# A change to a kernel

A Trainium2 kernel in Tile for eight cores. Each change is traced through the code before it is run; then its result is given, and at the end why.

## The inputs

From the reference program:

~~~python
D_MODEL = 2048
BATCH = 1
SEQ = 256
DEPTH = 1
D_MIX = D_MODEL
RET_HEADS = 4
RET_DK = 256
RET_DV = 256
RET_CHUNK = 128
ROPE_BASE = 10000.0
NSA_HEADS = 8
NSA_KV_GROUPS = 2
NSA_HPG = NSA_HEADS // NSA_KV_GROUPS
NSA_DH = 128
CMP_LEN = 32
CMP_STRIDE = 16
SEL_LEN = 64
SEL_TOPK = 16
SEL_Q_BLOCK = 64
WIN = 512
WIN_Q_BLOCK = 128
N_BRANCH = 3
REL_BUCKETS = 32
REL_MAX_DIST = 128
D_FF = 5632
EPS = 1e-6
NEG = -1e30
FORCE = 1e4
RET_W = RET_HEADS * RET_DV
NSA_W = NSA_HEADS * NSA_DH
KV_W = NSA_KV_GROUPS * NSA_DH
IN_SPLITS = [RET_HEADS * RET_DK, RET_HEADS * RET_DK, RET_W, RET_W, NSA_W,
             KV_W, KV_W, KV_W, KV_W, KV_W, KV_W, NSA_HEADS * N_BRANCH]
D_IN = sum(IN_SPLITS)
kernel_name = "hymba_retnet_nsa_macaron_block"
_drawn_inputs = setup_float32
def setup_float32(seed: int = 0) -> dict:
    key = jax.random.key(0)
    ks = jax.random.split(key, 24)
    f32 = jnp.float32
    def nrm(k, shape, scale):
        return jax.random.normal(k, shape, f32) * scale
    def gain(k, shape):
        return 1.0 + 0.05 * jax.random.normal(k, shape, f32)
    L, dh = CMP_LEN, NSA_DH
    return {
        "x": nrm(ks[0], (BATCH, SEQ, D_MODEL), 1.0),
        "ffn1_norm": gain(ks[1], (DEPTH, D_MODEL)),
        "ffn1_w1": nrm(ks[2], (DEPTH, D_MODEL, D_FF), D_MODEL ** -0.5),
        "ffn1_w3": nrm(ks[3], (DEPTH, D_MODEL, D_FF), D_MODEL ** -0.5),
        "ffn1_w2": nrm(ks[4], (DEPTH, D_FF, D_MODEL), D_FF ** -0.5),
        "mix_norm": gain(ks[5], (DEPTH, D_MODEL)),
        "w_in": nrm(ks[6], (DEPTH, D_MODEL, D_IN), D_MODEL ** -0.5),
        "ret_gn_gain": gain(ks[7], (DEPTH, RET_W)),
        "cmp_pe_k": nrm(ks[8], (DEPTH, L, dh), 0.1),
        "cmp_w1_k": nrm(ks[9], (DEPTH, L, dh, dh), (L * dh) ** -0.5),
        "cmp_w2_k": nrm(ks[10], (DEPTH, dh, dh), dh ** -0.5),
        "cmp_pe_v": nrm(ks[11], (DEPTH, L, dh), 0.1),
        "cmp_w1_v": nrm(ks[12], (DEPTH, L, dh, dh), (L * dh) ** -0.5),
        "cmp_w2_v": nrm(ks[13], (DEPTH, dh, dh), dh ** -0.5),
        "w_out": nrm(ks[14], (DEPTH, D_MIX, D_MODEL), D_MIX ** -0.5),
        "ffn2_norm": gain(ks[15], (DEPTH, D_MODEL)),
        "ffn2_w1": nrm(ks[16], (DEPTH, D_MODEL, D_FF), D_MODEL ** -0.5),
        "ffn2_w3": nrm(ks[17], (DEPTH, D_MODEL, D_FF), D_MODEL ** -0.5),
        "ffn2_w2": nrm(ks[18], (DEPTH, D_FF, D_MODEL), D_FF ** -0.5),
        "rel_bias": nrm(ks[19], (NSA_HEADS, REL_BUCKETS), 0.5),
        "final_norm": gain(ks[20], (D_MODEL,)),
    }
def setup_float32(seed=0):
    import zlib
    import numpy as np
    out = dict(_drawn_inputs(seed))
    spreads = {}
    factors = {'ret_gn_gain': 3.027, 'cmp_pe_k': 31.297, 'cmp_pe_v': 3.189, 'ffn2_norm': 3.023}
    for name, (base, spread) in spreads.items():
        noise = np.random.default_rng([zlib.crc32(name.encode()), seed]).standard_normal(out[name].shape)
        drawn = base * np.exp(spread * noise) if base else spread * noise
        out[name] = __import__('jax').numpy.asarray(drawn.astype(out[name].dtype))
    for name, factor in factors.items():
        out[name] = (out[name] * factor).astype(out[name].dtype)
    return out
def setup_inputs():
    return {k: jnp.asarray(v).astype(jnp.bfloat16) for k, v in setup_float32(0).items()}
~~~

## The kernel

This version passes the check below. Parts that the changes do not touch are left out, as marked.

~~~python
import numpy as np
import concourse.bass as bass
from concourse import mybir
BF = mybir.dt.bfloat16
F32 = mybir.dt.float32
I32 = mybir.dt.int32
ACT = mybir.ActivationFunctionType
OP = mybir.AluOpType
AX = mybir.AxisListType
AXES = ("core_a", "core_b", "hbm")
ALL = [list(range(8))]
EPS = 1e-6
NEG = -1e30
def input_shard_spec():
    col = (None, None, AXES)
    row = (None, AXES, None)
    return {
        "ffn1_w1": col, "ffn1_w3": col, "ffn1_w2": row,
        "ffn2_w1": col, "ffn2_w3": col, "ffn2_w2": row,
    }
def _bf16(a):
    import ml_dtypes
    return np.asarray(a, dtype=np.float32).astype(ml_dtypes.bfloat16)
def _bucket(n):
    n = np.maximum(n, 0)
    nf = np.maximum(n, 1).astype(np.float32)
    large = 16 + (np.log(nf / np.float32(16)) / np.float32(np.log(8.0)) * np.float32(16)).astype(np.int32)
    return np.where(n < 16, n, np.minimum(large, 31))
# ... lines 29 to 56 left out
FB = [(0, 128), (128, 128), (256, 128), (384, 64), (448, 128), (576, 128)]
W1O = [0, 128, 256, 384, 1152, 1280]
W3O = [768, 896, 1024, 448, 512, 640]
def kernel(tc, ins, outs):
    nc = tc.nc
    E = mybir.EngineType
    with tc.manual_schedule():
        _kernel(tc, ins, outs)
def _kernel(tc, ins, outs):
    nc = tc.nc
    V, S, G, T, Y = nc.vector, nc.scalar, nc.gpsimd, nc.tensor, nc.sync
    dr = {n: nc.inline_tensor(a, name="k_" + n) for n, a in _constants().items()}
    pid = nc.partition_id()
# ... lines 70 to 77 left out
    def load(out, in_, depth=None):
        depth = depth0[0] if depth is None else depth
        i = Y.dma_start(out=out, in_=in_)
        if depth and len(bulk) >= depth:
            tc.add_manual_dep(i.ins, bulk[-depth].ins.name, sync_dep, reason="bulk depth")
        if gate:
            tc.add_manual_dep(i.ins, gate.pop().ins.name, sync_dep, reason="behind an exchange")
        bulk.append(i)
    with tc.sbuf_pool(name="wt", bufs=1) as wp, tc.sbuf_pool(name="sb", bufs=1) as sb, \
            tc.sbuf_pool(name="tmp", bufs=3) as tp, tc.psum_pool(name="ps", bufs=1) as pp, \
            tc.tile_pool(name="dr", bufs=1, space=bass.MemoryType.DRAM) as dp:
        def ps_up(shape, dt=F32, name="up"):
            return pp.tile(shape, dt, tag="up", bufs=3, name=name)
        def ps_pg(shape, name="pg"):
            return pp.tile(shape, F32, tag="pg", bufs=1, name=name)
        def ps_pq(shape, name="pq"):
            return pp.tile(shape, F32, tag="pq", bufs=1, name=name)
        def ps_ms(shape, dt=F32, name="ms"):
            return pp.tile(shape, dt, tag="ms", bufs=3, name=name)
        def t1k(shape, dt, name):
            return tp.tile(shape, dt, tag="t1k", bufs=6, name=name)
        def t2k(shape, dt, name):
            return tp.tile(shape, dt, tag="t2k", bufs=2, name=name)
        def sends():
            return [sb.tile([128, 8, 16, 16], BF, tag=f"snd{t}", name=f"snd{t}") for t in range(2)]
        ident = sb.tile([128, 128], BF, name="ident")
        S.dma_start(out=ident[:], in_=dr["ident"][:, :])
        gains = sb.tile([64, 128], BF, name="gains")
        S.dma_start(out=gains[0:16, :], in_=ins["ffn1_norm"][0].rearrange("(k p) -> k p", p=128))
        S.preload_act_table(ACT.Silu)
        xn = [sb.tile([128, 2048], BF, tag=f"xn{t}", name=f"xn{t}") for t in range(2)]
        xg = sb.tile([128, 16, 256], BF, tag="xg", name="xg")
        def load_x(c):
            for t in range(2):
                load(xn[t][:, 1024 * c:1024 * c + 1024], ins["x"][0, 128 * t:128 * t + 128, 1024 * c:1024 * c + 1024])
        load_x(0)
        onesm = sb.tile([128, 128], BF, name="onesm")
        V.memset(onesm[:], 1.0 / 2048)
        for i, a in enumerate((ins["mix_norm"][0], ins["ffn2_norm"][0], ins["final_norm"])):
            G.dma_start(out=gains[16 * i + 16:16 * i + 32, :], in_=a.rearrange("(k p) -> k p", p=128))
        epsc = sb.tile([128, 1], F32, name="epsc")
        V.memset(epsc[:], EPS)
        rbT = sb.tile([33, 2], BF, name="rbT")
        V.memset(rbT[:], NEG)
        G.dma_start(out=rbT[0:32, :], in_=ins["rel_bias"][bass.ds(h4 * 2, 2), :].rearrange("h b -> b h"))
        oh = t1k([33, 384], BF, "oh")
        G.dma_start(out=oh[:], in_=dr["oh"][:, :])
        xrow = wp.tile([16, 2, 2048], BF, tag="wkv", name="xrow")
        w13 = {}
        w2 = {}
        def load_up(f, part, hook={}):
            if part == 0:
                w13[f] = wp.tile([128, 16, 1408], BF, tag="w13", name="w13")
            w = w13[f]
            s1 = ins[f"{f}_w1"][0].rearrange("(k p) f -> p k f", p=128)
            s3 = ins[f"{f}_w3"][0].rearrange("(k p) f -> p k f", p=128)
            for k, k1 in ((0, 1), (1, 4), (4, 6), (6, 8), (8, 12), (12, 16)) if part == 0 else ((0, 4), (4, 8), (8, 12), (12, 16)):
                ks = slice(k, k1)
                if k in hook:
                    hook[k]()
                if part == 0:
                    load(w[:, ks, 0:448], s1[:, ks, 0:448])
                    yield
                    load(w[:, ks, 768:1152], s3[:, ks, 0:384])
                    yield
                else:
                    load(w[:, ks, 448:768], s3[:, ks, 384:704])
                    yield
                    load(w[:, ks, 1152:1408], s1[:, ks, 448:704])
                    yield
        def alloc_dn(f):
            w2[f] = wp.tile([128, 6, 2048], BF, tag="w2", name="w2")
        def load_dn(f):
            w = w2[f]
            for c in range(0, 2048, 1024):
                for j, (o, n) in enumerate(FB):
                    load(w[0:n, j, c:c + 1024], ins[f"{f}_w2"][0, o:o + n, c:c + 1024])
        def run(*gens):
            for g in gens:
                for _ in g:
                    pass
        run(load_up("ffn1", 0, {4: lambda: load_x(1)}))
        load(xrow[:], ins["x"][0].rearrange("(t p) d -> p t d", t=2)[bass.ds(pid * 16, 16), :, :])
        run(load_up("ffn1", 1))
        alloc_dn("ffn1")
        load_dn("ffn1")
        G.memset(w2["ffn1"][64:128, 3, :], 0.0)
        cs = sb.tile([128, 3, 256], F32, name="cs")
        dec = sb.tile([128, 2, 128], F32, name="dec")
        rgain = sb.tile([128, 256], BF, name="rgain")
        rowv = sb.tile([128, 1], F32, name="rowv")
        def recv(tag, name, n=256):
            return [sb.tile([128, 8, n], BF, tag=f"{tag}{t}", name=f"{name}{t}") for t in range(2)]
        ra1, ga1, kvr = recv("ra", "ra1"), recv("ga", "ga1"), recv("kvr", "kvr", 192)
        ccs = []
        def send(dst, src, a2a):
            cc, i = ccs[-1]
            sem = cc.sems[i]
            ccs[-1][1] += 1
            if a2a:
                inc = cc.remote_dma_broadcast_einops(dst, src, remote_sem=sem, rearrange="R p S f -> S p R f")
            else:
                inc = cc.remote_dma_broadcast_einops(dst, src, remote_sem=sem, repeat="R p f -> S p R f")
            return lambda: cc.wait_inc(sem, inc, acquire=[dst])
        tick = sb.tile([1, 8], F32, name="tick")
        def fence():
            gate[:] = [G.memset(tick[:], 0.0)]
        def rsq(y, x, t):
            yi = y.bitcast(I32)
            V.tensor_scalar(out=yi, in0=x.bitcast(I32), scalar1=1, scalar2=None, op0=OP.logical_shift_right)
            V.tensor_scalar(out=yi, in0=yi, scalar1=-1, scalar2=0x5F3759DF, op0=OP.mult, op1=OP.add)
            for _ in range(3):
                V.tensor_tensor(out=t, in0=y, in1=y, op=OP.mult)
                V.scalar_tensor_tensor(out=t, in0=t, scalar=-0.5, in1=x, op0=OP.mult, op1=OP.mult)
                V.scalar_tensor_tensor(out=y, in0=t, scalar=1.5, in1=y, op0=OP.add, op1=OP.mult)
        def kv3(ap):
            return ap.rearrange("p (k n) -> p k n", k=16)
        def partial(j0s, lhs, rhs, snd, four=True):
            nj = len(j0s)
            banks = [(ps_pg if four and q == 3 else ps_up)([128, 4, 128], name=f"pd{q}") for q in range(4 if four else 3)]
            def mm(q, js):
                if q == len(banks):
                    banks.append(ps_up([128, 4, 128], name=f"pd{q}"))
                for b in range(4):
                    for j in js:
                        T.matmul(banks[q][:, b, :], lhs(j, 4 * q + b), rhs(j), start=(b == 0 and j == j0s[0]),
                                 stop=(j == j0s[-1]), skip_group_check=True)
            def ev(q):
                o = snd[:, :, 4 * q:4 * q + 4, :].rearrange("p r k n -> p k r n")
                i = banks[q][:].rearrange("p k (r n) -> p k r n", r=8)
                if q % 2 == 0:
                    V.tensor_copy(o, i)
                else:
                    S.activation(o, i, ACT.Copy)
            return mm, ev
        last, fold = [None], [None]
        def reduce_norm(t, rcv, res, half, g0, snd, transpose, newton, split=False):
            ps = ps_ms([128, 256])
            for s in range(8):
                last[0] = T.matmul(ps[:], ident[:], rcv[:, s, :], start=(s == 0), stop=(s == 7))
            V.scalar_tensor_tensor(out=res, in0=ps[:], scalar=half, in1=res, op0=OP.mult, op1=OP.add)
            sq = tp.tile([128, 16, 16], BF, tag="sq2", name="sq2", bufs=2)
            S.activation(sq[:], kv3(res), ACT.Square)
            gb_ = gcol[:, g0:g0 + 16].unsqueeze(2).to_broadcast([128, 16, 16])
            if transpose:
                y = tp.tile([128, 2, 16, 8], BF, tag="zf", name="zf", bufs=2)
                V.tensor_tensor(out=y[:].rearrange("p j n c -> p c j n"), in0=kv3(res).rearrange("p (c j) n -> p c j n", j=2),
                                in1=gb_.rearrange("p (c j) n -> p c j n", j=2), op=OP.mult)
            else:
                y = t1k([128, 16, 16], F32, "xgn")
                V.tensor_tensor(out=y[:], in0=kv3(res), in1=gb_, op=OP.mult)
            yield
            N = 1 if transpose else 16
            pst = ps_ms([128, N])
            if transpose:
                for k in range(0, 16, 8):
                    T.matmul(pst[:], sq[:, k:k + 8, :].rearrange("p k n -> p (k n)"), onesm[:, 0:1], start=(k == 0), stop=(k == 8))
                pcol = tp.tile([128, 1], F32, tag="pcol", name="pcol", bufs=2)
                V.tensor_copy(pcol[:], pst[:])
                pt = ps_ms([128, 2, 128], BF)
                for j in range(2):
                    T.transpose(pt[:, j, :], y[:, j].rearrange("p n c -> p (n c)"), ident[:])
                pst = ps_ms([128, 1])
                T.matmul(pst[:], fold[0][:], pcol[:], start=True, stop=True)
            else:
                for k in range(16):
                    T.matmul(pst[:], onesm[:], sq[:, k, :], start=(k == 0), stop=(k == 15))
            ms = tp.tile([128, 3, 16], F32, tag="msv", name="msv", bufs=2)
            if newton:
                V.tensor_scalar(out=ms[:, 0, 0:N], in0=pst[:], scalar1=EPS, scalar2=None, op0=OP.add)
                rsq(ms[:, 1, 0:N], ms[:, 0, 0:N], ms[:, 2, 0:N])
            else:
                S.activation(ms[:, 0, 0:N], pst[:], ACT.Ln, bias=epsc[:, 0:1])
                S.activation(ms[:, 1, 0:N], ms[:, 0, 0:N], ACT.Exp, scale=-0.5)
            if split:
                yield
            if transpose:
                V.tensor_scalar(out=snd, in0=pt[:].rearrange("p j d -> p (j d)"), scalar1=ms[:, 1, 0:1], scalar2=None, op0=OP.mult)
            else:
                V.tensor_tensor(out=kv3(snd), in0=y[:], in1=ms[:, 1, :].unsqueeze(1).to_broadcast([128, 16, 16]), op=OP.mult)
            yield
        with tc.collective(replica_groups=ALL, shared_outs=[a[:] for a in ra1 + ga1 + kvr], sems=15) as cc:
            ccs.append([cc, 0])
            gcol = sb.tile([128, 64], F32, name="gcol")
            def gain_cols(r0, r1):
                psg = ps_ms([128, 64], BF)
                T.transpose(psg[:, 0:r1 - r0], gains[r0:r1, :], ident[r0:r1, r0:r1])
                V.tensor_copy(gcol[:, r0:r1], psg[:, 0:r1 - r0])
            identf = sb.tile([128, 128], F32, name="identf")
            V.tensor_copy(identf[:], ident[:])
            onesf = sb.tile([128, 128], F32, tag="onesf", name="onesf")
            G.memset(onesf[:], 1.0)
            sq = [sb.tile([128, 16, 128], BF, tag="snd1" if t else "snd0", name=f"sq{t}") for t in range(2)]
            def xpose(k0):
                for t in range(2):
                    tok = slice(128 * t, 128 * t + 128)
                    pt = ps_ms([128, 4, 128], BF)
                    for k in range(4):
                        T.transpose(pt[:, k, :], xn[t][:, 128 * (k0 + k):128 * (k0 + k) + 128], ident[:])
                    if t == 0 and k0 == 0:
                        gain_cols(0, 16)
                    if k0 == 4 and t == 1:
                        for k in range(4):
                            S.activation(xg[:, k0 + k, tok], pt[:, k, :], ACT.Copy, scale=gcol[:, k0 + k:k0 + k + 1])
                    else:
                        V.tensor_tensor(out=xg[:, k0:k0 + 4, tok], in0=pt[:],
                                        in1=gcol[:, k0:k0 + 4].unsqueeze(2).to_broadcast([128, 4, 128]), op=OP.mult)
            xpose(0)
            xpose(4)
            ssq = sb.tile([128, 2], F32, name="ssq")
# ... lines 288 to 290 left out
            h1 = sb.tile([128, 6, 256], BF, tag="h", name="h1")
            R0 = sb.tile([128, 256], F32, tag="R0", name="R0")
# ... lines 293 to 302 left out
            def up1a(hook):
                banks = [ps_up([128, 2, 256], name=f"up{j}") for j in range(3)]
                for k in range(16):
                    if k in hook:
                        hook[k]()
                    for j in range(3):
                        for s, o in enumerate((W1O[j], W3O[j])):
                            T.matmul(banks[j][:, s, :], w[:, k, o:o + 128], xg[:, k, :],
                                     start=(k == 0 and s == 0), stop=(k == 15), skip_group_check=True)
                for j in range(3):
                    glu_r(banks[j][:, 0, :], banks[j][:, 1, :], 0, h1[:, j, :], 128, slice(0, 256))
            def up1b(t, cut):
                tok = slice(128 * t, 128 * t + 128)
                b0 = ps_ms([128, 3, 128], name="upb0") if t else ps_pg([128, 3, 128], name="upb0")
                b1 = ps_ms([128, 2, 128], name="upb1") if t else ps_pq([128, 2, 128], name="upb1")
                acc = [(b0[:, 0, :], 384), (b0[:, 1, :], W1O[4]), (b0[:, 2, :], W3O[4]),
                       (b1[:, 0, :], W1O[5]), (b1[:, 1, :], W3O[5])]
                for k in range(16):
                    if k == cut:
                        yield
                    for i, (p, o) in enumerate(acc):
                        T.matmul(p, w[:, k, o:o + 128], xg[:, k, tok], start=(k == 0 and i in (0, 3)), stop=(k == 15),
                                 skip_group_check=True)
                glu_r(b0[0:64, 0, :], b0[64:128, 0, :], 64, h1[0:64, 3, tok], 64, tok)
                glu_r(b0[:, 1, :], b0[:, 2, :], 0, h1[:, 4, tok], 128, tok)
                glu_r(b1[:, 0, :], b1[:, 1, :], 0, h1[:, 5, tok], 128, tok)
                yield
            dgs = []
            udr = dp.tile([2, 128, 384], BF, name="udr")
            tb = sb.tile([128, 2, 256], BF, name="tb")
            usb = sb.tile([2, 384], BF, name="usb")
            def stats():
                ms0 = tp.tile([128, 3, 2], F32, tag="ms0", name="ms0", bufs=1)
                V.tensor_scalar(out=ms0[:, 0, :], in0=ssq[:], scalar1=1.0 / 2048, scalar2=EPS, op0=OP.mult, op1=OP.add)
                rsq(ms0[:, 1, :], ms0[:, 0, :], ms0[:, 2, :])
                for t in range(2):
                    dg = t1k([128, 128], F32, "dg")
                    V.tensor_scalar(out=dg[:], in0=identf[:], scalar1=ms0[:, 1, t:t + 1], scalar2=None, op0=OP.mult)
                    dgs.append(dg)
                gain_cols(0, 64)
                psu = ps_ms([2, 384])
                T.matmul(psu[:], rbT[:], oh[:], start=True, stop=True)
                V.tensor_copy(usb[:], psu[:])
            def rows():
                pr = ps_ms([128, 2, 128])
                for t in range(2):
                    T.matmul(pr[:, t, :], onesf[:], dgs[t][:], start=True, stop=True)
                V.tensor_copy(R0[:], pr[:].rearrange("p a b -> p (a b)"))
            up1a({2: lambda: xpose(8), 4: lambda: xpose(12), 6: stats, 11: rows})
            xres = sb.tile([128, 2, 256], F32, name="xres")
            pxs = ps_ms([128, 2, 16, 16], BF)
            for t in range(2):
                for k in range(16):
                    T.transpose(pxs[:, t, k, :], xrow[:, t, 128 * k:128 * k + 128], ident[0:16, 0:16])
            V.tensor_copy(xres[:], pxs[:].rearrange("p t k n -> p t (k n)"))
            next(up1b(0, None))
            up1b1 = up1b(1, 13)
            next(up1b1)
            wi = wp.tile([128, 16384], BF, name="wi")
            wqr = wi[:].rearrange("p (b k f) -> p b k f", b=4, k=16)
            wqn = wi[:, 0:4096].rearrange("p (k f) -> p k f", k=16)
            wgt6 = wp.tile([128, 16, 6], BF, name="wgt6")[:]
            cw = wi[:, 8192:16384].rearrange("p (i c j f) -> p i c j f", i=2, c=16, j=2)
            wkv = wp.tile([128, 16, 256], BF, tag="wkv", name="wkv")
            wiv = ins["w_in"][0].rearrange("(k p) f -> p k f", p=128)
            cw2 = wp.tile([128, 2, 128], BF, name="cw2")
            pe = wp.tile([32, 2, 128], BF, name="pe")
            for k in range(0, 16, 4):
                load(wkv[:, k:k + 4, :], wiv[:, k:k + 4, bass.ds(pid * 192 + 5056, 256)])
            bulk.clear()
            with tc.If((pid & 1) == 0) as br:
                for i in range(4):
                    if i == 2:
                        load(cs[:], dr["cs"][:, :, :], depth=3)
                        load(dec[:], dr["dec"][bass.ds(h4 * 128, 128), :].rearrange("p (a b) -> p a b", a=2), depth=3)
                        load(rgain[:], ins["ret_gn_gain"][0:1, bass.ds(h4 * 256, 256)].to_broadcast([128, 256]), depth=3)
                    for k in range(0, 16, 4):
                        load(wqr[:, i, k:k + 4, :], wiv[:, k:k + 4, bass.ds(h4 * 256 + 1024 * i, 256)], depth=3)
            bulk.clear()
            with br.Else():
                G.dma_start(out=udr[:, :, :], in_=usb[:].unsqueeze(1).to_broadcast([2, 128, 384]))
                ua = udr[:, :, :]
                G.dma_start(out=tb[:], in_=bass.AP(ua.tensor, ua.offset, [[383, 128], [128 * 384, 2], [1, 256]]))
                for k in range(0, 16, 4):
                    load(wqn[:, k:k + 4, :], wiv[:, k:k + 4, bass.ds(h4 * 256 + 4096, 256)], depth=3)
                load(wgt6, wiv[:, :, bass.ds(h4 * 6 + 6656, 6)], depth=3)
                load(rowv[:], dr["rowv"][:, :])
                for i, n in enumerate("kv"):
                    load(pe[:, i, :], ins["cmp_pe_" + n][0], depth=0)
                    load(cw2[:, i, :], ins["cmp_w2_" + n][0], depth=0)
                for i, n in enumerate("kv"):
                    src = ins["cmp_w1_" + n][0].rearrange("(c l) d f -> c (l d) f", l=2).rearrange("c (p j) f -> p c j f", j=2)
                    for c in range(0, 16, 4):
                        load(cw[:, i, c:c + 4], src[:, c:c + 4], depth=2)
            bulk.clear()
            def down(f, t, h, snd, between={}, firsts=3):
                mm, ev = partial(list(range(6)), lambda j, b: w2[f][:, j, 128 * b:128 * b + 128], h, snd)
                a, b = [0, 1, 2], [3, 4, 5]
                if firsts == 3:
                    steps = [(0, a), (1, a), (2, a), (0, b), (1, b), (2, b), (3, range(6))]
                else:
                    steps = [(0, a), (1, a), (0, b), (1, b), (2, range(6)), (3, range(6))]
                for i, (q, js) in enumerate(steps):
                    mm(q, js)
                    if js is not a:
                        ev(q)
                    for one in between.get(i, ()):
                        next(one)
            def flat(s):
                return s[:].rearrange("p r k n -> p r (k n)")
            snd = sends()
            x1s = [sb.tile([128, 256], BF, tag=f"xs{t}", name=f"x1s{t}") for t in range(2)]
            waits = [None] * 4
            down("ffn1", 0, lambda j: h1[:, j, 0:128], snd[0], firsts=2)
            waits[0] = send(ra1[0][:], flat(snd[0]), True)
            waits[0]()
            def rn1(t):
                return reduce_norm(t, ra1[t], xres[:, t, :], 0.5, 16, x1s[t][:], False, False)
            next(up1b1)
            S.preload_act_table_set("natural_log_exp_and_others")
            rn = rn1(0)
            down("ffn1", 1, lambda j: h1[:, j, 128:256], snd[1], {1: [rn], 2: [rn]})
            waits[2] = send(ga1[0][:], x1s[0][:], False)
            waits[2]()
            waits[1] = send(ra1[1][:], flat(snd[1]), True)
            kvs = [sb.tile([128, 192], BF, name=f"kvs{t}") for t in range(2)]
            xot = [sb.tile([128, 16, 8, 16], BF, tag=f"xn{t}", name=f"xo{t}") for t in range(2)]
            xos = [xo[:].rearrange("p k r n -> p k (r n)") for xo in xot]
            def natural(t):
                xo = xot[t]
                v = ga1[t][:].rearrange("p r (k n) -> p k r n", k=16)
                V.tensor_copy(xo[:, 0:8], v[:, 0:8])
                V.tensor_copy(xo[:, 8:16], v[:, 8:16])
            def kv_proj(t, nat=True, between=None):
                if nat:
                    natural(t)
                pk = ps_ms([128, 192])
                for k in range(16):
                    if between and k == 9:
                        between()
                    T.matmul(pk[:], xos[t][:, k, :], wkv[:, k, 64:256], start=(k == 0), stop=(k == 15))
                S.activation(kvs[t][:], pk[:], ACT.Copy)
            kv_proj(0)
            wkv0 = send(kvr[0][:], kvs[0][:], False)
            waits[1]()
            alloc_dn("ffn2")
            V.memset(w2["ffn2"][64:128, 3, :], 0.0)
            rb = ra3 = ra1
            gb = ga3 = ga1
            def gk(g, k):
                return g[:].rearrange("p r (k n) -> p r k n", k=16)[:, :, k, :]
            qkT = [sb.tile([128, 4, 128], BF, name=f"qkT{t}") for t in range(2)]
            vN = [sb.tile([128, 256], BF, name=f"vN{t}") for t in range(2)]
            gN = [sb.tile([128, 256], BF, name=f"gN{t}") for t in range(2)]
            yT = [sb.tile([128, 2, 128], BF, name=f"yT{t}") for t in range(2)]
            kvT = sb.tile([128, 2, 256], BF, name="kvT")
            kcT = sb.tile([128, 2, 2, 256], BF, name="kcT")
            kvn = [sb.tile([128, 4, 128], BF, name=f"kvn{t}") for t in range(2)]
            kcd = sb.tile([128, 2, 2, 2, 64], BF, name="kcd")
            ped = sb.tile([32, 2, 2, 2, 64], BF, name="ped")
            gat = [sb.tile([128, 6], F32, name=f"gat{t}") for t in range(2)]
            hdn = sb.tile([128, 2, 16], BF, name="hdn")
            cpe = sb.tile([128, 2], F32, name="cpe")
            kcm = sb.tile([128, 16], BF, name="kcm")
            vcm = sb.tile([16, 128], BF, name="vcm")
            mixt = [sb.tile([128, 512], F32, name=f"mixt{t}") for t in range(2)]
            sTs = [sb.tile([128, 2, 128], BF, name=f"sT{t}") for t in range(2)]
            ybs = [sb.tile([128, 256], BF, name=f"yb{t}") for t in range(2)]
            smx = [sb.tile([128, 2, 2, 3], F32, name=f"smx{t}") for t in range(2)]
            pTs = [sb.tile([128, 2, 4, 128], BF, name=f"pTs{t}") for t in range(2)]
            cae = [[sb.tile([128, 2, 8], F32, name=f"c{i}{t}") for i in "ae"] for t in range(2)]
            wgts = [sb.tile([128, 2, 3], F32, name=f"wgt{t}") for t in range(2)]
            pcms = [sb.tile([128, 2, 16], BF, name=f"pcm{t}") for t in range(2)]
            def warm(n):
                wm = ps_ms([128, 512], name="wm")
                for _ in range(n):
                    T.matmul(wm[:], ident[:], wkv[:, 0:2, :].rearrange("p k f -> p (k f)"), start=True, stop=True)
            def qk_ret(t, pT, bs):
                for b in bs:
                    for k in range(16):
                        T.matmul(pT[:, b, :], wqr[:, b // 2, k, 128 * (b % 2):128 * (b % 2) + 128], gk(ga1[t], k),
                                 start=(k == 0), stop=(k == 15))
            def rotary(t, pT):
                tok = slice(128 * t, 128 * t + 128)
                m1 = t2k([128, 4, 128], F32, "m1")
                m2 = t2k([128, 2, 2, 128], F32, "m2")
                pT4 = pT[:].rearrange("p (a b) n -> p a b n", a=2)
                V.tensor_tensor(out=m1[:], in0=pT[:], in1=cs[:, 0:1, tok].to_broadcast([128, 4, 128]), op=OP.mult)
                V.tensor_tensor(out=m2[:, :, 0, :], in0=pT4[:, :, 1, :], in1=cs[:, 2:3, tok].to_broadcast([128, 2, 128]), op=OP.mult)
                V.tensor_tensor(out=m2[:, :, 1, :], in0=pT4[:, :, 0, :], in1=cs[:, 1:2, tok].to_broadcast([128, 2, 128]), op=OP.mult)
                V.tensor_tensor(out=qkT[t][:], in0=m1[:], in1=m2[:].rearrange("p a b n -> p (a b) n"), op=OP.add)
            def v_ret(t):
                pN = ps_up([128, 256])
                for k in range(16):
                    T.matmul(pN[:], xos[t][:, k, :], wqr[:, 2, k, :], start=(k == 0), stop=(k == 15))
                S.activation(vN[t][:], pN[:], ACT.Copy)
            def g_ret(t, pN, cuts):
                for k in range(16):
                    if k in cuts:
                        yield
                    T.matmul(pN[:], xos[t][:, k, :], wqr[:, 3, k, :], start=(k == 0), stop=(k == 15))
                yield
            def gate_ret(t, pN):
                e = mixt[t][:, 0:256]
                a = mixt[t][:, 256:512]
                S.activation(e, pN[:], ACT.Exp, scale=-1.0)
                V.tensor_tensor(out=a, in0=pN[:], in1=rgain[:], op=OP.mult)
                S.activation(e, e, ACT.Ln, bias=1.0)
                S.activation(e, e, ACT.Exp, scale=-1.0)
                V.tensor_tensor(out=gN[t][:], in0=a, in1=e, op=OP.mult)
            def scores_ret(t):
                nb = t + 1
                sT = sTs[t]
                pS = ps_ms([128, 2, 128])
                for i in range(nb):
                    for c in range(2):
                        T.matmul(pS[:, i, :], qkT[t - i][:, 2 + c, :], qkT[t][:, c, :], start=(c == 0), stop=(c == 1))
                V.tensor_tensor(out=sT[:, 0:nb, :], in0=pS[:, 0:nb, :], in1=dec[:, 0:nb, :], op=OP.mult)
            def apply_ret(t):
                nb = t + 1
                sT = sTs[t]
                pY = ps_up([128, 256])
                for i in range(nb):
                    T.matmul(pY[:], sT[:, i, :], vN[t - i][:], start=(i == 0), stop=(i == nb - 1))
                return pY
            def norm_a(t, pY, yn=None):
                st = tp.tile([128, 6], F32, tag="st", name="st", bufs=2)
                mv = tp.tile([128, 2], F32, tag="mv", name="mv", bufs=2)
                V.bn_stats(out=st[:], in_=pY[:])
                V.bn_aggr(out=mv[:], in_=st[:])
                rs = tp.tile([128, 2], F32, tag="rs", name="rs", bufs=2)
                S.activation(rs[:, 1:2], mv[:, 1:2], ACT.Ln, bias=epsc[:, 0:1])
                S.activation(rs[:, 0:1], rs[:, 1:2], ACT.Exp, scale=-0.5)
                yn = t1k([128, 256], F32, "yn") if yn is None else yn
                V.tensor_scalar(out=yn[:], in0=pY[:], scalar1=mv[:, 0:1], scalar2=rs[:, 0:1], op0=OP.subtract, op1=OP.mult)
                return yn
            def norm_b(t, yn):
                yb = ybs[t]
                V.tensor_tensor(out=yb[:], in0=yn[:], in1=gN[t][:], op=OP.mult)
                return yb
            def out_ret(t, yb):
                pt = ps_ms([128, 2, 128], BF)
                for m in range(2):
                    T.transpose(pt[:, m, :], yb[:, 128 * m:128 * m + 128], ident[:])
                V.tensor_copy(yT[t][:], pt[:])
            def q_nsa(t, pT, bs=(0, 1)):
                for b in bs:
                    for k in range(16):
                        T.matmul(pT[:, b, :], wqn[:, k, 128 * b:128 * b + 128], gk(ga1[t], k), start=(k == 0), stop=(k == 15))
                if 1 in bs:
                    S.activation(qkT[t][:, 0:2, :], pT[:, 0:2, :], ACT.Copy, scale=128 ** -0.5)
            def gates_nsa(t):
                pG = ps_ms([128, 6])
                for k in range(16):
                    T.matmul(pG[:], xos[t][:, k, :], wgt6[:, k, :], start=(k == 0), stop=(k == 15))
                S.activation(gat[t][:], pG[:], ACT.Exp, scale=-1.0)
            def doubled(out, in_):
                n = out.shape[0]
                V.tensor_copy(out, in_.rearrange("p (d j) -> p j d", j=2).unsqueeze(2).to_broadcast([n, 2, 2, 64]))
            def kc_store(pt, c0, n):
                V.tensor_copy(kcT[0:64, :, :, c0:c0 + n], pt[0:64].rearrange("p (i j) n -> p i j n", i=2))
                o = 1 if c0 == 0 else 0
                V.tensor_copy(kcT[64:128, :, :, c0 + o - 1:c0 + n - 1],
                              pt[64:128, :, o:n].rearrange("p (i j) n -> p i j n", i=2))
            def kv_prep(t):
                v = kvr[t][:].rearrange("p r f -> p (r f)").rearrange("p (s f) -> p s f", s=6)[:, :, bass.ds(g2 * 128, 128)]
                V.tensor_copy(kvn[t][:], v[:, 2:6])
                for i in range(2):
                    doubled(kcd[:, i], v[:, i])
            def kv_turn(t):
                pt = ps_ms([128, 2, 128], BF)
                for i in range(2):
                    T.transpose(pt[:, i, :], kvn[t][:, 2 * i, :], ident[:])
                V.tensor_copy(kvT[:, :, 128 * t:128 * t + 128], pt[:])
                pt = ps_ms([128, 4, 128], BF)
                for i in range(2):
                    for j in range(2):
                        T.transpose(pt[:, 2 * i + j, :], kcd[:, i, j].rearrange("p l d -> p (l d)"), ident[:])
                kc_store(pt[:], 128 * t, 128)
            def cmp_pe():
                for i in range(2):
                    doubled(ped[:, i], pe[:, i, :])
                pp_ = ps_ms([128, 4, 32], BF)
                for i in range(2):
                    for j in range(2):
                        T.transpose(pp_[:, 2 * i + j, :], ped[:, i, j].rearrange("p l d -> p (l d)"), ident[0:32, 0:32])
                kc_store(pp_[:], 128, 32)
            def compress_mm(t):
                n0, n = (0, 7) if t == 0 else (7, 8)
                a, e = cae[t]
                m = 9 if t == 0 else 8
                pc = ps_ms([128, 2, 3, 9])
                for i in range(2):
                    for l in range(32):
                        st = 16 * n0 + l - l % 2
                        T.matmul(pc[:, i, :, 0:m], cw[:, i, l // 2, l % 2, :],
                                 kcT[:, i, l % 2, st:st + 16 * (m - 1) + 1:16].unsqueeze(1).to_broadcast([128, 3, m]),
                                 start=(l == 0), stop=(l == 31))
                if t == 0:
                    V.tensor_copy(cpe[:], pc[:, :, 0, 8])
                V.tensor_tensor(out=a[:, :, 0:n], in0=pc[:, :, 0, 0:n], in1=cpe[:].unsqueeze(2).to_broadcast([128, 2, n]), op=OP.add)
                S.activation(e[:, :, 0:n], a[:, :, 0:n], ACT.Exp, scale=-1.0)
            def compress_h(t):
                n0, n = (0, 7) if t == 0 else (7, 8)
                a, e = cae[t]
                V.tensor_scalar(out=e[:, :, 0:n], in0=e[:, :, 0:n], scalar1=1.0, scalar2=None, op0=OP.add)
                V.reciprocal(e[:, :, 0:n], e[:, :, 0:n])
                V.tensor_tensor(out=hdn[:, :, n0:n0 + n], in0=e[:, :, 0:n], in1=a[:, :, 0:n], op=OP.mult)
            def compress_out(t):
                N = 7 if t == 0 else 15
                pk = ps_ms([128, 16])
                T.matmul(pk[:, 0:N], cw2[:, 0, :], hdn[:, 0, 0:N], start=True, stop=True)
                V.tensor_copy(kcm[:, 0:N], pk[:, 0:N])
                pv = ps_ms([16, 128])
                T.matmul(pv[0:N, :], hdn[:, 1, 0:N], cw2[:, 1, :], start=True, stop=True)
                S.activation(vcm[0:N, :], pv[0:N, :], ACT.Copy)
            class Soft:
                def __init__(self, t):
                    self.t, self.K = t, 128 * (t + 1)
                    self.N = 7 if t == 0 else 15
                    self.T0 = 128 if t == 0 else 0
                    self.mx, self.sm = smx[t][:, 0], smx[t][:, 1]
                    self.pr = mixt[t][:].bitcast(BF).rearrange("p (h b n) -> p h b n", h=2, b=2)
                    self.pcm = pcms[t]
                def logits(self):
                    t, K = self.t, self.K
                    self.pS = []
                    for h in range(2):
                        pS = ps_up([128, 2, 256])
                        for b in range(2):
                            T.matmul(pS[:, b, 0:K], ident[:], tb[:, h, self.T0:256], start=True, stop=False,
                                     skip_group_check=True)
                            for kb in range(t + 1):
                                ks = slice(128 * kb, 128 * kb + 128)
                                T.matmul(pS[:, b, ks], qkT[t][:, h, :], kvT[:, b, ks], start=False, stop=(kb == t),
                                         skip_group_check=True)
                        self.pS.append(pS)
                def exps(self, h):
                    K = self.K
                    V.tensor_reduce(out=self.mx[:, h, 1:3], in_=self.pS[h][:, :, 0:K], op=OP.max, axis=AX.X, negate=True)
                    for b in range(2):
                        S.activation(self.pr[:, h, b, 0:K], self.pS[h][:, b, 0:K], ACT.Exp, bias=self.mx[:, h, 1 + b:2 + b],
                                     accum_out=self.sm[:, h, 1 + b:2 + b])
                def cmp_branch(self):
                    t, N = self.t, self.N
                    off = self.T0 + 31
                    pC = ps_ms([128, 2, 16])
                    for h in range(2):
                        T.matmul(pC[:, h, 0:N], ident[:], tb[:, h, off:off + 16 * (N - 1) + 1:16], start=True, stop=False)
                        T.matmul(pC[:, h, 0:N], qkT[t][:, h, :], kcm[:, 0:N], start=False, stop=True)
                    V.tensor_reduce(out=self.mx[:, :, 0], in_=pC[:, :, 0:N], op=OP.max, axis=AX.X, negate=True)
                    for h in range(2):
                        S.activation(self.pcm[:, h, 0:N], pC[:, h, 0:N], ACT.Exp, bias=self.mx[:, h, 0:1],
                                     accum_out=self.sm[:, h, 0:1])
                def wgt(self, b0, b1):
                    t = self.t
                    w = wgts[t][:, :, b0:b1]
                    V.scalar_tensor_tensor(out=w, in0=gat[t][:].rearrange("p (h b) -> p h b", h=2)[:, :, b0:b1], scalar=1.0,
                                           in1=self.sm[:, :, b0:b1], op0=OP.add, op1=OP.mult)
                    V.reciprocal(w, w)
                    if b0 == 0 and t == 0:
                        V.tensor_scalar(out=w, in0=w, scalar1=rowv[:, 0:1], scalar2=None, op0=OP.mult)
                def scale(self, b0, b1):
                    t, N, K = self.t, self.N, self.K
                    for h in range(2):
                        for b in range(b0, b1):
                            x = self.pr[:, h, b - 1, 0:K] if b else self.pcm[:, h, 0:N]
                            V.tensor_scalar(out=x, in0=x, scalar1=wgts[t][:, h, b:b + 1], scalar2=None, op0=OP.mult)
# ... lines 671 to 682 left out
                def out(self, hook):
                    t, nb, N = self.t, self.t + 1, self.N
                    pt = ps_ms([128, 2, 128], BF)
                    for h in range(2):
                        T.transpose(pt[0:N, h, :], self.pcm[:, h, 0:N], ident[:])
                    pTc = tp.tile([16, 2, 128], BF, tag="pTc", name="pTc", bufs=1)
                    V.tensor_copy(pTc[0:N], pt[0:N])
                    hook()
                    for h in range(2):
                        po = ps_ms([128, 128])
                        for b in range(2):
                            for kb in range(nb):
                                T.matmul(po[:], kvn[kb][:, 1 + 2 * b, :], pTs[t][:, h, nb * b + kb, :],
                                         start=(b == 0 and kb == 0), stop=False)
                        T.matmul(po[:], vcm[0:N, :], pTc[0:N, h, :], start=False, stop=True)
                        if h:
                            V.tensor_copy(yT[t][:, h, :], po[:])
                        else:
                            S.activation(yT[t][:, h, :], po[:], ACT.Copy)
            def outproj(t, snd):
                mm, ev = partial([0, 1], lambda j, b: wo[:, j, 128 * b:128 * b + 128], lambda j: yT[t][:, j, :], snd, False)
                for q in range(4):
                    mm(q, [0, 1])
                    ev(q)
# ... lines 707 to 726 left out
            wo = sb.tile([128, 2, 2048], BF, tag="xg", name="wo")
# ... lines 728 to 732 left out
            for _ in range(9):
                next(rest[0])
            wkv0()
            waits[3]()
            pg = [ps_pg([128, 256], name="pg0"), None]
            with tc.If((pid & 1) == 0) as br:
                rotary(0, pq[0])
                v_ret(0)
                natural(1)
                scores_ret(0)
                gr = g_ret(0, pg[0], (5,))
                next(gr)
                kv_proj(1, False)
            with br.Else():
# ... lines 747 to 749 left out
                sf0.logits()
                warm(2)
                sf0.exps(0)
                sf0.exps(1)
# ... lines 754 to 756 left out
                compress_h(0)
                kv_proj(1, False, lambda: compress_out(0))
                sf0.scale(1, 3)
            wkv1 = send(kvr[1][:], kvs[1][:], False)
            wkv1()
            pq[1] = ps_pq([128, 4, 128], name="pq1")
            with tc.If((pid & 1) == 0) as br:
                pY = apply_ret(0)
                yn = norm_a(0, pY)
                next(gr)
                gate_ret(0, pg[0])
                yb = norm_b(0, yn)
                qk_ret(1, pq[1], (0, 1))
                out_ret(0, yb)
                qk_ret(1, pq[1], (2,))
                outproj(0, snd[0])
                qk_ret(1, pq[1], (3,))
            with br.Else():
                sf0.cmp_branch()
                sf0.turn()
                q_nsa(1, pq[1], (0,))
                sf0.wgt(0, 1)
                sf0.scale(0, 1)
                q_nsa(1, pq[1], (1,))
                def fill():
                    gates_nsa(1)
                    kv_prep(1)
                sf0.out(fill)
                outproj(0, snd[0])
                kv_turn(1)
            wx = [None] * 8
            wx[0] = send(rb[0][:], flat(snd[0]), True)
            fence()
            run(rest[0])
            for _ in range(2):
                next(rest[1])
            wx[0]()
            x2s = [sb.tile([128, 256], BF, tag=f"xs{t}", name=f"x2s{t}") for t in range(2)]
            def rn2(t, newton, split=False):
                return reduce_norm(t, rb[t], xres[:, t, :], 1.0, 32, x2s[t][:], False, newton, split)
            pg[1] = ps_pg([128, 256], name="pg1")
            yns = sb.tile([128, 256], F32, tag="R0", name="yns")
            with tc.If((pid & 1) == 0) as br:
                rotary(1, pq[1])
                v_ret(1)
                scores_ret(1)
                gr = g_ret(1, pg[1], (6, 11))
                next(gr)
                rn = rn2(0, False)
                next(rn)
                pY = apply_ret(1)
                norm_a(1, pY, yns)
                next(gr)
                next(rn)
                next(gr)
            with br.Else():
                sf1 = Soft(1)
                sf1.logits()
                sf1.exps(0)
                sf1.exps(1)
                compress_mm(1)
                sf1.wgt(1, 3)
                compress_h(1)
                sf1.scale(1, 3)
                warm(4)
                rn = rn2(0, False, True)
                next(rn)
                compress_out(1)
                sf1.cmp_branch()
                next(rn)
                sf1.wgt(0, 1)
                sf1.scale(0, 1)
                next(rn)
                warm(2)
            wx[2] = send(gb[0][:], x2s[0][:], False)
            fence()
            run(rest[1])
            load_dn("ffn2")
            fold[0] = sb.tile([128, 128], F32, tag="onesf", name="fold")
            load(fold[0][:], dr["fold"][:, :])
            with tc.If((pid & 1) == 0) as br:
                gate_ret(1, pg[1])
                warm(8)
                yb = norm_b(1, yns)
                out_ret(1, yb)
                warm(2)
                outproj(1, snd[1])
            with br.Else():
                sf1.turn()
                warm(1)
                sf1.out(lambda: warm(1))
                outproj(1, snd[1])
            rn = [None, rn2(1, True)]
            wx[1] = send(rb[1][:], flat(snd[1]), True)
            wx[2]()
            wx[1]()
            w = w13["ffn2"]
            h2a = sb.tile([128, 2, 6, 128], BF, tag="h", name="h2")
            h2 = [h2a[:, t] for t in range(2)]
            V.memset(h2a[64:128, :, 3, :], 0.0)
            snd = sends()
            def up2(t, steps):
                for i in range(3):
# ... lines 860 to 878 left out
            S.preload_act_table(ACT.Silu)
            step = lambda g: [lambda: next(g)]
            up2(0, {(1, 2): step(rn[1]), (2, 1): step(rn[1])})
            wx[3] = send(gb[1][:], x2s[1][:], False)
            down("ffn2", 0, lambda j: h2[0][:, j, :], snd[0])
            wx[4] = send(ra3[0][:], flat(snd[0]), True)
            wx[3]()
            wx[4]()
            ox = [sb.tile([128, 256], BF, tag=f"xs{t}", name=f"ox{t}") for t in range(2)]
# ... lines 888 to 900 left out
            tc.add_manual_dep(Y.dma_start(out=ov[0], in_=ga3[0][:]).ins, last[0].ins.name, sync_dep, reason="after the exchange")
# ... lines 902 to 907 left out
~~~

## The check

Each version is built for the chip and then run in the instruction-level simulator with its race detector on. The run must end, and the outputs must be finite and agree with the reference within bounds. A version can fail by a data race, a semaphore race, a deadlock, NaN or inf, wrong values, a read of memory that it has not written, or a refusal by the build. The simulator fills memory that was never written with NaN and refuses most reads of bytes that still belong to an earlier tile. Tile gives a tile its slot at its first write; tiles of one tag take their slots in the order in which the code first writes them, while other ready work may be reordered; a deadlock over slots is found when the kernel is built.

## Change 1, to the kernel above

~~~diff
--- before.py
+++ after.py
@@ -122,7 +122,7 @@
         G.dma_start(out=rbT[0:32, :], in_=ins["rel_bias"][bass.ds(h4 * 2, 2), :].rearrange("h b -> b h"))
         oh = t1k([33, 384], BF, "oh")
         G.dma_start(out=oh[:], in_=dr["oh"][:, :])
-        xrow = wp.tile([16, 2, 2048], BF, tag="wkv", name="xrow")
+        xrow = sb.tile([128, 2, 256], BF, tag="xrow", name="xrow")
         w13 = {}
         w2 = {}
         def load_up(f, part, hook={}):
@@ -157,7 +157,7 @@
                 for _ in g:
                     pass
         run(load_up("ffn1", 0, {4: lambda: load_x(1)}))
-        load(xrow[:], ins["x"][0].rearrange("(t p) d -> p t d", t=2)[bass.ds(pid * 16, 16), :, :])
+        load(xrow[:], ins["x"][0].rearrange("(t p) (c f) -> (p c) t f", t=2, c=8)[bass.ds(pid * 128, 128), :, :])
         run(load_up("ffn1", 1))
         alloc_dn("ffn1")
         load_dn("ffn1")
@@ -205,7 +205,10 @@
             def ev(q):
                 o = snd[:, :, 4 * q:4 * q + 4, :].rearrange("p r k n -> p k r n")
                 i = banks[q][:].rearrange("p k (r n) -> p k r n", r=8)
-                if q % 2 == 0:
+                if q == 3:
+                    V.tensor_copy(o[:, 0:2], i[:, 0:2])
+                    S.activation(o[:, 2:4], i[:, 2:4], ACT.Copy)
+                elif q % 2 == 0:
                     V.tensor_copy(o, i)
                 else:
                     S.activation(o, i, ACT.Copy)
@@ -350,14 +353,16 @@
                 V.tensor_copy(R0[:], pr[:].rearrange("p a b -> p (a b)"))
             up1a({2: lambda: xpose(8), 4: lambda: xpose(12), 6: stats, 11: rows})
             xres = sb.tile([128, 2, 256], F32, name="xres")
-            pxs = ps_ms([128, 2, 16, 16], BF)
-            for t in range(2):
-                for k in range(16):
-                    T.transpose(pxs[:, t, k, :], xrow[:, t, 128 * k:128 * k + 128], ident[0:16, 0:16])
-            V.tensor_copy(xres[:], pxs[:].rearrange("p t k n -> p t (k n)"))
+            def residual():
+                pxs = ps_ms([128, 2, 2, 128], BF)
+                for t in range(2):
+                    for j in range(2):
+                        T.transpose(pxs[:, t, j, :], xrow[:, t, 128 * j:128 * j + 128], ident[:])
+                    V.tensor_copy(xres[:, t].rearrange("p (c j n) -> p j n c", j=2, n=16),
+                                  pxs[:, t].rearrange("p j (n c) -> p j n c", c=8))
+                yield
             next(up1b(0, None))
-            up1b1 = up1b(1, 13)
-            next(up1b1)
+            next(up1b(1, None))
             wi = wp.tile([128, 16384], BF, name="wi")
             wqr = wi[:].rearrange("p (b k f) -> p b k f", b=4, k=16)
             wqn = wi[:, 0:4096].rearrange("p (k f) -> p k f", k=16)
@@ -418,10 +423,9 @@
             waits[0]()
             def rn1(t):
                 return reduce_norm(t, ra1[t], xres[:, t, :], 0.5, 16, x1s[t][:], False, False)
-            next(up1b1)
             S.preload_act_table_set("natural_log_exp_and_others")
             rn = rn1(0)
-            down("ffn1", 1, lambda j: h1[:, j, 128:256], snd[1], {1: [rn], 2: [rn]})
+            down("ffn1", 1, lambda j: h1[:, j, 128:256], snd[1], {0: [residual()], 2: [rn], 3: [rn]})
             waits[2] = send(ga1[0][:], x1s[0][:], False)
             waits[2]()
             waits[1] = send(ra1[1][:], flat(snd[1]), True)
@@ -458,7 +462,7 @@
             kvT = sb.tile([128, 2, 256], BF, name="kvT")
             kcT = sb.tile([128, 2, 2, 256], BF, name="kcT")
             kvn = [sb.tile([128, 4, 128], BF, name=f"kvn{t}") for t in range(2)]
-            kcd = sb.tile([128, 2, 2, 2, 64], BF, name="kcd")
+            kcd = sb.tile([128, 2, 2, 2, 64], BF, tag="xrow", name="kcd")
             ped = sb.tile([32, 2, 2, 2, 64], BF, name="ped")
             gat = [sb.tile([128, 6], F32, name=f"gat{t}") for t in range(2)]
             hdn = sb.tile([128, 2, 16], BF, name="hdn")
@@ -545,11 +549,11 @@
                 for m in range(2):
                     T.transpose(pt[:, m, :], yb[:, 128 * m:128 * m + 128], ident[:])
                 V.tensor_copy(yT[t][:], pt[:])
-            def q_nsa(t, pT, bs=(0, 1)):
+            def q_nsa(t, pT, bs=(0, 1), ks=(0, 16)):
                 for b in bs:
-                    for k in range(16):
+                    for k in range(*ks):
                         T.matmul(pT[:, b, :], wqn[:, k, 128 * b:128 * b + 128], gk(ga1[t], k), start=(k == 0), stop=(k == 15))
-                if 1 in bs:
+                if 1 in bs and ks[1] == 16:
                     S.activation(qkT[t][:, 0:2, :], pT[:, 0:2, :], ACT.Copy, scale=128 ** -0.5)
             def gates_nsa(t):
                 pG = ps_ms([128, 6])
@@ -777,11 +781,12 @@
                 q_nsa(1, pq[1], (0,))
                 sf0.wgt(0, 1)
                 sf0.scale(0, 1)
-                q_nsa(1, pq[1], (1,))
+                q_nsa(1, pq[1], (1,), (0, 8))
                 def fill():
-                    gates_nsa(1)
+                    q_nsa(1, pq[1], (1,), (8, 16))
                     kv_prep(1)
                 sf0.out(fill)
+                gates_nsa(1)
                 outproj(0, snd[0])
                 kv_turn(1)
             wx = [None] * 8
@@ -798,17 +803,15 @@
             yns = sb.tile([128, 256], F32, tag="R0", name="yns")
             with tc.If((pid & 1) == 0) as br:
                 rotary(1, pq[1])
+                next(g_ret(1, pg[1], ()))
+                gate_ret(1, pg[1])
                 v_ret(1)
                 scores_ret(1)
-                gr = g_ret(1, pg[1], (6, 11))
-                next(gr)
                 rn = rn2(0, False)
                 next(rn)
                 pY = apply_ret(1)
                 norm_a(1, pY, yns)
-                next(gr)
                 next(rn)
-                next(gr)
             with br.Else():
                 sf1 = Soft(1)
                 sf1.logits()
@@ -817,12 +820,12 @@
                 compress_mm(1)
                 sf1.wgt(1, 3)
                 compress_h(1)
+                warm(3)
+                compress_out(1)
+                sf1.cmp_branch()
                 sf1.scale(1, 3)
-                warm(4)
                 rn = rn2(0, False, True)
                 next(rn)
-                compress_out(1)
-                sf1.cmp_branch()
                 next(rn)
                 sf1.wgt(0, 1)
                 sf1.scale(0, 1)
@@ -835,8 +838,7 @@
             fold[0] = sb.tile([128, 128], F32, tag="onesf", name="fold")
             load(fold[0][:], dr["fold"][:, :])
             with tc.If((pid & 1) == 0) as br:
-                gate_ret(1, pg[1])
-                warm(8)
+                warm(3)
                 yb = norm_b(1, yns)
                 out_ret(1, yb)
                 warm(2)
~~~

### Trace

1. The hunks in diff order.
 - `xrow`: [16,2,2048] in `wp` under tag "wkv" becomes [128,2,256] in `sb` under tag "xrow".
 - Its load: the source view becomes `(p c) t f`, sliced at `pid * 128`.
 - `ev`: for q == 3, VectorE copies k 0:2 and ScalarE copies k 2:4 of one bank into `snd`.
 - `residual()`: a generator with a [128,2,2,128] BF "ms" tile, four transposes and two copies into `xres`.
 - `up1b(1, None)`: runs in one piece ahead of the If.
 - `down("ffn1", 1)`: hooks {0: residual, 2: rn, 3: rn}.
 - `kcd`: takes tag "xrow".
 - `q_nsa`: gains `ks`. Block b=1 of t=1 is split 0..7 and 8..15 around the start of `sf0.out`, and `gates_nsa(1)` moves after it.
 - Even branch: `g_ret(1)` and `gate_ret(1)` move to the front of the third If.
 - Odd branch: `compress_out(1)` and `cmp_branch` move ahead of `scale(1, 3)`. Warm counts change.

2. Is the new load in bounds, and are its axes legal? `x[0]` is 256 by 2048, so t=2, p=128, c=8, f=256. p has stride 2048 and c has stride 256 with count 8, and 8·256 = 2048, so (p c) merges to one axis of 1024 rows with step 256. For pid=0 the slice is rows 0..127, for pid=7 rows 896..1023. Row q means p = 16·pid + q//8 and c = q%8. The destination takes its partitions from dim 0 with whole rows of [2,256], which is the shape the Trainium skill's SBUF page requires. In bounds.

3. Does `residual` reproduce the old `xres`? The old layout is column k·16+n of plane t, holding feature 128k+partition of token n. Transposing `xrow[:, t, 128*j:128*j+128]` puts f' on partitions and q = 8n+c on the free axis. The feature is 256c+128j+f' = 128(2c+j)+f', so k = 2c+j. The copy's destination is `p (c j n) -> p j n c`, at c·32+j·16+n = (2c+j)·16+n. Trial: n=3, c=5, j=1 reads q=43 and writes 179 = 11·16+3, with k=11. Last: n=15, c=7, j=1 reads 127 and writes 255. The source view `p j (n c) -> p j n c` has matching sizes 2,16,8. The values match.

4. Are these operands legal? Each transpose takes BF [128,128] with `ident[:]` [128,128] and writes BF output. `pxs` is 2·2·128·2 = 1024 bytes, inside one bank. Output runs are 128 elements with unit step, each starting at a multiple of 256 bytes, which is where the PSUM page says a 2-byte transpose lands correctly. VectorE reads bf16 from PSUM and writes fp32 to SBUF, with one PSUM input. For t=1 TensorE writes the bank while VectorE may read t=0; it is one tile, and the tracker serializes two engines on one bank of a tensor. Closed.

5. Is `xres` written before its first read? `rn1(0)` is only a generator when made; its body begins at the first `next`, at step 2 of `down`. `residual` runs in `between[0]`, and writes both t planes. The second `next(rn)` comes at step 3 and writes `x1s[0]`, after which the code reads `send(ga1[0][:], x1s[0][:], False)`. With `split` False there are exactly two yields. Closed by key order 0 < 2 < 3.

6. Does the shared tag hurt `xrow` or `kcd`? `xrow` is 2·256·2 = 1024 bytes and `kcd` is 2·2·2·64·2 = 1024 bytes per partition, so the `sb` sum does not grow. `xrow`'s last reader is the transposes in `down("ffn1", 1)`. `kcd` is first written by `doubled(kcd[:, i], ...)` in `kv_prep`, which reads `kvr`. `kvr[0]` is filled only by the exchange `wkv0`, sent after that `down`, so the first write waits on TensorE work already past. No cycle. `wkv` now has its slot to itself, so its loads merely lose a wait; nothing else read that slot.

7. Does finishing `up1b(1, None)` early break anything? `k == None` never holds, so all 16 k run, then the three `glu_r`, then the final yield. It uses two of three "ms" slots and frees them before `residual`. `h1[..., 128:256]` is complete before `down("ffn1", 1)`, and the Silu work is issued before `preload_act_table_set`. The body of `glu_r` is left out; only its position moves. The old second `next(up1b1)` is removed with its generator. Closed.

8. The split `ev(3)`: is it a PSUM conflict? VectorE reads `i[:, 0:2]` and ScalarE reads `i[:, 2:4]` of `banks[3]`, the same bank on all quadrants. The Trainium skill's PSUM page says read against read by two engines collides. Neither has a data edge on the other, so ordering must come from Tile. Tile's bank tracker serializes any same-bank pair of two engines within a tensor, reads included, and `banks[3]` is one tile. `manual_schedule` is used around tiles whose semaphores Tile still makes. So the pair is ordered, at a cost in time only.

9. Do the two halves cover `snd`? `o` is [128,4,8,16] for k 12..15; VectorE writes 12,13 and ScalarE 14,15. The send reads `flat(snd)` and depends on both. In `outproj`, with `four` False, `mm(3)` first appends an "up" tile, so `banks[3]` exists. Closed.

10. Does the split group in `q_nsa` keep its sum? b=0 finishes k=15 with stop. b=1 starts at k=0 and clears the bits of pq's bank, not its data; 1..7 accumulate. Between come `sf0.out` transposes into an "ms" bank, which is another bank, so no `first_mm` reaches pq. Then 8..15 accumulate with stop at 15. The Copy to `qkT[1][:, 0:2, :]` needs `1 in bs and ks[1] == 16`: skipped on (0,8) and on bs (0,), taken once on (8,16). `qkT[1]` is next read in `sf1.logits`, in the following If. Closed.

11. `gates_nsa(1)` after `sf0.out`: `gat[1]` is read first by `sf1.wgt(1, 3)`, later. Its input `xos[1]` was already needed by `kv_proj(1, False)`. The later half of `q_nsa` reads `ga1[1]`, but a remote write to `ga1[1]` is `wx[3]`, sent after `wx[0]`, `wx[2]` and `wx[1]`, each carrying work behind these reads. No new overlap.

12. Even branch: `g_ret(1, pg[1], ())` has no cut, so one `next` does k 0..15. `gate_ret` then reads pg and writes `mixt[1]` and `gN[1]`. ScalarE and VectorE both read `pN`, one tile, ordered by the same rule as step 8. `rn2(0, False)` has two yields and two `next`. `norm_b(1, yns)` reads `gN[1]` in the next If. pg is freed earlier than before, and `gr` is not used again.

13. Odd branch: `compress_h(1)` fills `hdn` 7..14, `compress_out(1)` makes `kcm` and `vcm` 0..14, and then `cmp_branch` reads `kcm` and writes `sm[..., 0]`. `wgt(0, 1)` follows. `scale(1, 3)` needs only `wgt(1, 3)`, already issued. `rn2(0, False, True)` has three yields and three `next`. The "ms" tiles (wm, pk, pv, pC, ps) each have their readers before a fourth is needed. The body of `turn` is left out; its input `pr` is scaled by then. Closed.

14. Weighing: no fault stands. The riskiest new access is the ScalarE read of `banks[3]` beside the VectorE read of the same bank; it closes on both being accesses of one tile that Tile serializes by bank. Next is the index map of `residual`, closed by k = 2c+j. The forecast is a pass, with small doubt left over the omitted lines.

Verdict before the run: it passes the check (chance of passing: 88 in 100).

### Result

The version passed the check.

## Why change 1 passed

A near version deadlocked:

~~~text
concourse.bass_interp.DeadlockException: Deadlock detected!
Tile wkv_618 (needed by I-621, InstDMACopy from kernel.py::80) is waiting for a slot of tag 'wkv' (without tag= or offset=, a tile's tag is its name) of pool 'wt' (bufs=1); all of that tag's slots are held by xrow_139.
If the tiles on a line above must be live at the same time, raise bufs= for their tag or give some of them another tag.
Core 0, ins I-622, InstDMACopy from kernel.py::80 deadlocked waiting for instruction I-621, InstDMACopy from kernel.py::80 to start in instruction I-622
[cut]
~~~

From that version to this one:

~~~diff
--- before.py
+++ after.py
@@ -123,5 +123,5 @@
         oh = t1k([33, 384], BF, "oh")
         G.dma_start(out=oh[:], in_=dr["oh"][:, :])
-        xrow = wp.tile([16, 2, 2048], BF, tag="wkv", name="xrow")
+        xrow = sb.tile([128, 2, 256], BF, tag="xrow", name="xrow")
         w13 = {}
         w2 = {}
@@ -158,5 +158,5 @@
                     pass
         run(load_up("ffn1", 0, {4: lambda: load_x(1)}))
-        load(xrow[:], ins["x"][0].rearrange("(t p) d -> p t d", t=2)[bass.ds(pid * 16, 16), :, :])
+        load(xrow[:], ins["x"][0].rearrange("(t p) (c f) -> (p c) t f", t=2, c=8)[bass.ds(pid * 128, 128), :, :])
         run(load_up("ffn1", 1))
         alloc_dn("ffn1")
@@ -355,9 +355,10 @@
             xres = sb.tile([128, 2, 256], F32, name="xres")
             def residual():
-                pxs = ps_ms([128, 2, 16, 16], BF)
+                pxs = ps_ms([128, 2, 2, 128], BF)
                 for t in range(2):
-                    for k in range(16):
-                        T.transpose(pxs[:, t, k, :], xrow[:, t, 128 * k:128 * k + 128], ident[0:16, 0:16])
-                V.tensor_copy(xres[:], pxs[:].rearrange("p t k n -> p t (k n)"))
+                    for j in range(2):
+                        T.transpose(pxs[:, t, j, :], xrow[:, t, 128 * j:128 * j + 128], ident[:])
+                    V.tensor_copy(xres[:, t].rearrange("p (c j n) -> p j n c", j=2, n=16),
+                                  pxs[:, t].rearrange("p j (n c) -> p j n c", c=8))
                 yield
             next(up1b(0, None))
@@ -462,5 +463,5 @@
             kcT = sb.tile([128, 2, 2, 256], BF, name="kcT")
             kvn = [sb.tile([128, 4, 128], BF, name=f"kvn{t}") for t in range(2)]
-            kcd = sb.tile([128, 2, 2, 2, 64], BF, name="kcd")
+            kcd = sb.tile([128, 2, 2, 2, 64], BF, tag="xrow", name="kcd")
             ped = sb.tile([32, 2, 2, 2, 64], BF, name="ped")
             gat = [sb.tile([128, 6], F32, name=f"gat{t}") for t in range(2)]
~~~

The pass turns on who holds slots when `residual()` runs late. In the kernel before the change, the `xrow` transposes stood straight after `up1a`, ahead of the `load(wkv[:, k:k + 4, :], ...)` loop, so one slot of tag "wkv" served both tiles. The change moves `residual()` into `down("ffn1", 1)`, written after those loads and after the first If.

The near version has that late place with `xrow = wp.tile(..., tag="wkv")`. Its message names the holder and the waiter: `wkv_618`, needed by I-621, waits for the only slot, held by `xrow_139`, and I-622 waits for I-621 to start. Likely the cycle closes through the If, whose SP loads stand behind the stuck load and which comes before the transposes that would release `xrow`; the cut message does not print that part.

Here `xrow = sb.tile(..., tag="xrow", ...)` leaves tag "wkv" to `wkv` alone. The new sharer, `kcd`, is safe: its first write, in `kv_prep`, reads `kvr`, filled by an exchange sent after `down("ffn1", 1)`, so `xrow` has been read out. The deciding rule, from the message: with `bufs=1` a tile waits until the holder of its tag's slot is released.

On a chip. No chip run of this version is shown, and a pass in the simulator leaves that open.

The trace in hindsight. The forecast was right. Step 6 decided it: it closed the `kcd` reuse and noted that `wkv` has its slot to itself. It said the loads "merely lose a wait" and did not see that, with `residual()` moved, the old tag would have made that wait endless.

Step 3 is false in one number: "n=3, c=5, j=1 reads q=43"; q = 8·3+5 = 29. The write at 179 is right. Step 1 places `g_ret(1)` and `gate_ret(1)` at the front of "the third If"; in the printed code that If is at least the fourth, and `rotary(1, pq[1])` still stands before them. Step 13 gives every "ms" tile a reader, but `warm` only writes `wm` and nothing reads it. Neither slip changes the forecast.

The pass settles the doubts about the `residual` index map and the split `ev` in the simulator. Steps 7 and 13 touched the left-out `glu_r` and `turn`, with only their position or inputs used.

To carry over. When a change moves a tile's last read later, check whether any tile of the same single-slot tag is first written between the old place and the new one.
